# A change to a kernel

A Trainium2 kernel in Tile for eight cores. Each change is traced through the code before it is run; then its result is given, and at the end why.

## The inputs

From the reference program:

~~~python
D_MODEL = 1024
BATCH = 1
SEQ = 1024
DEPTH = 1
N_MEM = 256
D_MIX = D_MODEL
POOL_WIDTH = D_MIX // 4
POOL_WINDOWS = (2, 4, 8, 16)
POOL_GROUP = POOL_WIDTH // 4
CONV_WIDTH = D_MIX // 4
CONV_KSIZE = 31
NSA_WIDTH = D_MIX - POOL_WIDTH - CONV_WIDTH
HEAD_DIM = 64
N_HEADS = NSA_WIDTH // HEAD_DIM
N_KV = 2
Q_PER_KV = N_HEADS // N_KV
KV_WIDTH = N_KV * HEAD_DIM
CMP_LEN = 32
CMP_STRIDE = 16
CMP_HIDDEN = 256
SEL_BLOCK = 64
N_SELECT = 16
WINDOW = 512
Q_BLOCK = 128
N_BRANCH = 3
N_BUCKETS = 32
MAX_EXACT = 16
MAX_DISTANCE = 128
XA_HEADS = 4
XA_HEAD_DIM = D_MODEL // XA_HEADS
D_FF = 4 * D_MODEL
EPS = 1e-6
NEG_INF = -1e30
FORCE = 1e30
IN_SPLITS = (POOL_WIDTH, 2 * CONV_WIDTH, NSA_WIDTH, 6 * KV_WIDTH, N_HEADS * N_BRANCH)
D_IN = POOL_WIDTH + 2 * CONV_WIDTH + NSA_WIDTH + 6 * KV_WIDTH + N_HEADS * N_BRANCH
kernel_name = 'hybrid_pool_conformer_nsa_decoder'
~~~

The reference program's inputs, by name, type and shape, before any split over the cores:

~~~text
x: bfloat16 [1, 1024, 1024]
mem: bfloat16 [1, 256, 1024]
rel_bias: bfloat16 [32, 8]
mix_pre_g: bfloat16 [1, 1024]
mix_post_g: bfloat16 [1, 1024]
w_in: bfloat16 [1, 1024, 2072]
pool_w: bfloat16 [1, 4, 64, 64]
pool_scale: bfloat16 [1, 256]
conv_w: bfloat16 [1, 31, 256]
conv_b: bfloat16 [1, 256]
conv_ln_g: bfloat16 [1, 256]
conv_ln_b: bfloat16 [1, 256]
conv_pw: bfloat16 [1, 256, 256]
cmp_k_pos: bfloat16 [1, 32, 64]
cmp_k_w1: bfloat16 [1, 2048, 256]
cmp_k_w2: bfloat16 [1, 256, 64]
cmp_v_pos: bfloat16 [1, 32, 64]
cmp_v_w1: bfloat16 [1, 2048, 256]
cmp_v_w2: bfloat16 [1, 256, 64]
w_out: bfloat16 [1, 1024, 1024]
xa_pre_g: bfloat16 [1, 1024]
xa_post_g: bfloat16 [1, 1024]
mem_g: bfloat16 [1, 1024]
xa_wq: bfloat16 [1, 1024, 1024]
xa_wk: bfloat16 [1, 1024, 1024]
xa_wv: bfloat16 [1, 1024, 1024]
xa_wo: bfloat16 [1, 1024, 1024]
mlp_pre_g: bfloat16 [1, 1024]
mlp_post_g: bfloat16 [1, 1024]
mlp_w1: bfloat16 [1, 1024, 4096]
mlp_w2: bfloat16 [1, 4096, 1024]
~~~

## The kernel

This version passes the check below. Parts that the changes do not touch are left out, as marked.

~~~python
import contextlib
import itertools
import math
import numpy as np
import ml_dtypes
from concourse import bass, mybir
BF = mybir.dt.bfloat16
F32 = mybir.dt.float32
ACT = mybir.ActivationFunctionType
ALU = mybir.AluOpType
AX = mybir.AxisListType
NEG = -1e30
EPS = 1e-6
# ... lines 14 to 20 stand in the diff
    large = 16 + (np.log(nf / np.float32(16)) / np.float32(math.log(128 / 16)) * np.float32(16)).astype(np.int32)
    return np.where(n < 16, n, np.minimum(large, 31))
def _onehot(dist):
    b = _bucket(dist)
# ... lines 25 to 32 left out
def kernel(tc, ins, outs):
    nc = tc.nc
    bf16 = ml_dtypes.bfloat16
    P = 128
    GRP = [list(range(8))]
    ident = np.eye(128, dtype=np.float32)
    anti = ident[::-1].copy()
# ... lines 40 to 49 left out
    win = np.repeat(np.array([2, 4, 8, 16], np.float32), 64)
    rbase = 1.0 / win
    rfirst = 1.0 / np.minimum(t1[None, :], win[:, None])
    rc_tab = np.stack([rfirst] + [np.repeat(rbase[:, None], 128, 1)] * 7)
# ... lines 54 to 63 left out
    g_ = lambda n: ins[n][0]
    x, mem, out = ins["x"][0], ins["mem"][0], outs[0][0]
    mm = nc.tensor.matmul
    tr = nc.tensor.transpose
    V, A, G, S = nc.vector, nc.scalar, nc.gpsimd, nc.sync
    with contextlib.ExitStack() as top:
        pid = S.partition_id()
        pidv = V.partition_id()
        keep = top.enter_context(tc.sbuf_pool(name="keep", bufs=1))
        wbig = top.enter_context(tc.sbuf_pool(name="wbig", bufs=2))
        psH = top.enter_context(tc.psum_pool(name="psH", bufs=1))
        psO = top.enter_context(tc.psum_pool(name="psO", bufs=1))
        psGs = contextlib.ExitStack()
        psG = psGs.enter_context(tc.psum_pool(name="psG", bufs=3))
        G_ = lambda: psG.tile([P, 1024], F32, name="G")
        Hb = psH.tile([P, 1024], BF, name="H")
        turn = [0]
        def H_():
            turn[0] ^= 1
            return Hb[:, 512 * turn[0]:512 * turn[0] + 512]
        O_ = lambda: psO.tile([P, 512], F32, name="O")
        def GB_():
            return G_()[:].bitcast(BF)
        early = contextlib.ExitStack()
        ep = early.enter_context(tc.sbuf_pool(name="ep", bufs=1, side="right"))
        e2 = early.enter_context(tc.sbuf_pool(name="e2", bufs=2, side="right"))
        e3 = early.enter_context(tc.sbuf_pool(name="e3", bufs=3, side="right"))
        e4 = early.enter_context(tc.sbuf_pool(name="e4", bufs=4, side="right"))
        pws = contextlib.ExitStack()
        pw = pws.enter_context(tc.sbuf_pool(name="pw", bufs=1))
        gB = pw.tile([P, 1024], BF, name="gB")
        A.dma_start(out=gB[:], in_=ins["mix_pre_g"][0:1, :].broadcast_to([P, 1024]))
        cst = keep.tile([P, 512], BF, name="cst")
        A.dma_start(out=cst[:], in_=d_c128[:, :])
        I, J, M3, SW = (cst[:, 128 * i:128 * i + 128] for i in range(4))
        xo = keep.tile([P, 1024], BF, name="xo")
        xh = pw.tile([32, 1024], BF, name="xh")
        S.dma_start(out=xo[:], in_=x[bass.ds(pid * 128, 128), :])
        prev = S.snap((pid + 7) % 8)
        S.dma_start(out=xh[:], in_=x.rearrange("(r q) d -> r q d", q=128)[bass.ds(prev, 1), 96:128, :].rearrange("a q d -> q (a d)"))
        w_in = g_("w_in").rearrange("(k p) n -> p k n", p=P)
        win_t = pw.tile([P, 8, 2072], BF, name="win_t")
        def load_w(c0, c1, k0=0, k1=8):
# ... lines 107 to 110 left out
        A.dma_start(out=e33[:], in_=d_c33[:, :])
        rb = ep.tile([33, 8], BF, name="rb")
        vec = pw.tile([64, 128], BF, name="vec")
        vec2 = ep.tile([24, 128], BF, name="vec2")
        cw = g_("conv_w")
        A.dma_start(out=vec[0:31, :], in_=cw[:, 0:128])
        A.dma_start(out=vec[31:62, :], in_=cw[:, 128:256])
        PSC, G_XA, G_MEM, G_MLP = 62, 64, 72, 80
        flag = ep.tile([P, 1], F32, name="flag")
        load_w(768, 1280)
        load_w(2048, 2072)
        S.dma_start(out=flag[:], in_=d_flag[bass.ds(pid, 1), :, :].rearrange("a p b -> p (a b)"))
        wz = keep.tile([P, 128], BF, name="wz")
        V.memset(wz[:], 0.0)
        nhalf = keep.tile([P, 1], F32, name="nhalf")
        G.memset(nhalf[:], -0.5)
        G.memset(rb[:], NEG)
        A.dma_start(out=rb[0:32, :], in_=ins["rel_bias"][:, :])
        A.dma_start(out=vec[62:64, :], in_=g_("pool_scale").rearrange("(a b) -> a b", b=128))
        warm = ep.tile([P, 1], F32, name="warm")
        A.activation(warm[:], nhalf[:], ACT.Exp)
        def spin(n):
            t = G_()
            for _ in range(n):
                mm(t[:, 0:512].rearrange("p (a b) -> p a b", a=4), lhsT=wz[:, 0:128], rhs=wz[:].unsqueeze(1).broadcast_to([P, 4, 128]), start=True, stop=True)
        def zero(t2d):
# ... lines 137 to 143 stand in the diff
        kc = [ep.tile([P, 64], BF, name=f"kc{g}") for g in range(2)]
        zero(kvall[:, 0:7, :].rearrange("p a b -> p (a b)"))
        zero(kf[0][:])
        zero(kf[1][:])
# ... lines 148 to 150 left out
        def rstd_of(ss, n, pool, name, parts=P):
            r = pool.tile([parts, 1], F32, name=name)
            G.tensor_scalar(r[:], ss, 1.0 / n, EPS, op0=ALU.mult, op1=ALU.add)
            G.tensor_tensor(r[:], r[:], nhalf[0:parts, :], op=ALU.pow)
            return r
        junk = ep.tile([P, 1024], BF, name="junk")
        ssx = ep.tile([P, 1], F32, name="ssx")
        ssh = ep.tile([32, 1], F32, name="ssh")
        A.activation(junk[:], xo[:], ACT.Square, accum_out=ssx[:])
        A.activation(junk[0:32, :], xh[:], ACT.Square, accum_out=ssh[:])
        rx = rstd_of(ssx[:], 1024, ep, "rx")
        rh = rstd_of(ssh[:], 1024, ep, "rh", 32)
        xn = pw.tile([P, 1024], BF, name="xn")
        xhn = pw.tile([32, 1024], BF, name="xhn")
        V.tensor_tensor(xn[:], xo[:], gB[:], op=ALU.mult)
        spin(16)
        vecT = keep.tile([P, 88], F32, name="vecT")
        for i in range(2):
            V.tensor_scalar(xn[:, 512 * i:512 * i + 512], xn[:, 512 * i:512 * i + 512], rx[:], None, op0=ALU.mult)
        hT = ep.tile([P, 8, 160], BF, name="hT")
        for i in range(2):
            tx = GB_()
            for k in range(4):
                kk = 4 * i + k
                tr(tx[:, 128 * k:128 * k + 128], xn[:, 128 * kk:128 * kk + 128], I)
            dst, src = hT[:, 4 * i:4 * i + 4, 32:160], tx[:, 0:512].rearrange("p (k t) -> p k t", t=128)
            if i == 0:
                V.tensor_copy(dst, src)
            else:
                A.copy(dst, src)
        vt = GB_()
        tr(vt[:, 0:64], vec[:, :], I[0:64, 0:64])
        V.tensor_copy(vecT[:, 0:64], vt[:, 0:64])
        bw = G_()
# ... lines 185 to 190 left out
        S.dma_start(out=wrow[:, :], in_=wsb[:])
        kvs = ep.tile([P, 512], BF, name="kvs")
        kv = G_()
        for k in range(8):
            for s, c0 in enumerate((1536, 1792)):
                mm(kv[:, 128 * s:128 * s + 128], lhsT=win_t[:, k, c0:c0 + 128], rhs=hT[:, k, 32:160], start=(k == 0 and s == 0), stop=(k == 7 and s == 1))
            mm(kv[:, 512:768].rearrange("p (a b) -> p a b", a=2), lhsT=hT[:, k, 32:160],
               rhs=win_t[:, k, 1536:2048].rearrange("p (a b) -> p a b", a=2)[:, :, 128:256], start=(k == 0), stop=(k == 7))
# ... lines 199 to 205 stand in the diff
        gather(kvall[:, 7:15, :], kvs[:], 0)
        mark = ep.tile([1, 1], F32, name="mark")
        sent = G.memset(mark[:], 0.0)
        G.memset(qpad[64:65, 0:4, :], 1.0)
        G.memset(qpad[0:1, 4:8, :], 1.0)
        for g in range(2):
            zero(kw[g][:])
            zero(kc[g][:])
        zero(callt[:, 0:7, :].rearrange("p a b -> p (a b)"))
        bdp = [ep.tile([P, 128], BF, name=f"bdp{b}") for b in range(2)]
        for b in range(2):
            zero(bdp[b][:])
        onesr = ep.tile([1, 128], BF, name="onesr")
        G.memset(onesr[:], 2.0)
        V.tensor_tensor(xhn[:], xh[:], gB[0:32, :], op=ALU.mult)
        V.tensor_scalar(xhn[:], xhn[:], rh[:], flag[0:32, :], op0=ALU.mult, op1=ALU.mult)
        th = GB_()
        for k in range(8):
            tr(th[:, 32 * k:32 * k + 32], xhn[:, 128 * k:128 * k + 128], I[0:32, 0:32])
        V.tensor_copy(hT[:, :, 0:32], th[:, 0:256].rearrange("p (k t) -> p k t", t=32))
        def after(dma, other):
            tc.add_manual_dep(dma.ins, other.ins.name, mybir.DependencyInfo(mybir.DependencyClass.Sync, mybir.DependencyReason.DATA), reason="queue order")
            return dma
        for g, row in ((0, 64), (1, 0)):
            S.dma_start(out=kf[g][row:row + 1, :], in_=d_mtab[:, bass.ds(pid * 128, 1024)])
            S.dma_start(out=kw[g][row:row + 1, :], in_=d_mtab[:, bass.ds(pid * 128 + 384, 640)])
        near = ep.tile([P, 8, 256], BF, name="near")
        after(S.dma_start(out=near[:], in_=bass.AP(wrow[:, :].tensor, 0, [[1, 128], [384, 8], [1, 256]])), sent)
        load_w(1280, 1536)
        posr = ep.tile([32, 128], BF, name="posr")
        cw1 = [ep.tile([P, 16, 256], BF, name=f"cw1{i}") for i in range(2)]
        cw2 = [ep.tile([P, 2, 64], BF, name=f"cw2{i}") for i in range(2)]
        for i, n in enumerate(("k", "v")):
            S.dma_start(out=posr[16 * i:16 * i + 16, :], in_=g_(f"cmp_{n}_pos").rearrange("(a b) d -> a (b d)", b=2))
        for i, n in enumerate(("k", "v")):
            S.dma_start(out=cw1[i][:], in_=g_(f"cmp_{n}_w1").rearrange("(c p) n -> p c n", p=P))
            S.dma_start(out=cw2[i][:], in_=g_(f"cmp_{n}_w2").rearrange("(c p) n -> p c n", p=P))
        load_w(0, 768, 0, 4)
        load_w(0, 768, 4, 8)
        for i, n in enumerate(["xa_pre_g", "mem_g", "mlp_pre_g"]):
            S.dma_start(out=vec2[8 * i:8 * i + 8, :], in_=g_(n).rearrange("(a b) -> a b", b=128))
        rc = ep.tile([P, 2, 128], F32, name="rc")
        S.dma_start(out=rc[:].rearrange("p a b -> p (a b)"), in_=d_rc[bass.ds(pid, 1), :, :].rearrange("a p b -> p (a b)"))
        pw_ = g_("pool_w")
        for b in range(2):
            S.dma_start(out=bdp[b][0:64, 0:64], in_=pw_[2 * b])
            S.dma_start(out=bdp[b][64:128, 64:128], in_=pw_[2 * b + 1])
        cb = ep.tile([1, 256], BF, name="cb")
        S.dma_start(out=cb[:], in_=ins["conv_b"][:, :])
        for g, row in ((0, 64), (1, 0)):
            S.dma_start(out=kc[g][row:row + 1, :], in_=d_ctab[:, bass.ds(pid * 8, 64)])
        diag = ep.tile([P, 2, 31, 128], BF, name="diag")
        def tap(eng, i):
            b, t = divmod(i, 31)
            if eng is A:
                A.activation(diag[:, b, t, :], I, ACT.Copy, scale=vecT[:, i:i + 1])
            else:
                eng.tensor_scalar(diag[:, b, t, :], I, vecT[:, i:i + 1], None, op0=ALU.mult)
        oq = G_()
        for j in range(4):
            for k in range(8):
                for g in range(2):
                    c0 = 768 + 256 * g + 64 * j
# ... lines 269 to 281 left out
        def compress_keys():
            okc = G_()
            for i in range(2):
                for k in range(8):
                    mm(okc[:, 160 * i:160 * i + 160], lhsT=win_t[:, k, 1280 + 128 * i:1408 + 128 * i], rhs=hT[:, k, :], start=(k == 0), stop=(k == 7))
                if i == 0:
                    yield
            okc3 = okc[:, 0:320].rearrange("p (i t) -> p i t", i=2)
            kcT = ep.tile([P, 2, 160], BF, name="kcT")
            kp = ep.tile([P, 2, 2, 160], BF, name="kp")
            A.copy(kcT[:], okc3)
            V.tensor_copy(kp[0:64, :, 0, :], okc3[0:64])
            V.tensor_copy(kp[64:128, :, 1, 0:159], okc3[64:128, :, 1:160])
            yield
            mm(okc[:, 512:832], lhsT=SW, rhs=kcT[:].rearrange("p i t -> p (i t)"), start=True, stop=True)
            okw3 = okc[:, 512:832].rearrange("p (i t) -> p i t", i=2)
            A.copy(kp[0:64, :, 1, :], okw3[0:64])
            V.tensor_copy(kp[64:128, :, 0, 0:159], okw3[64:128, :, 1:160])
            yield
            tp = GB_()
            tr(tp[:, 0:32], posr[:, :], I[0:32, 0:32])
            posT = ep.tile([P, 32], BF, name="posT")
            V.tensor_copy(posT[:], tp[:, 0:32])
            for i in range(2):
                for c8 in range(2):
                    o_ = 16 + 16 * c8
                    for g in range(2):
                        src = kp[:, i, g, o_:o_ + 128].rearrange("p (b c h) -> p c b h", c=8, h=2)[:, :, :, 0]
                        V.tensor_tensor(blk[:, i, 8 * c8:8 * c8 + 8, 8 * g:8 * g + 8], src,
                                        posT[:, 16 * i + 8 * c8:16 * i + 8 * c8 + 8].unsqueeze(2).broadcast_to([P, 8, 8]), op=ALU.add)
            yield
        def projections():
            pu = G_()
            for b in range(2):
                for k in range(8):
                    mm(pu[:, 160 * b:160 * b + 160], lhsT=win_t[:, k, 128 * b:128 * b + 128], rhs=hT[:, k, :], start=(k == 0), stop=(k == 7))
                A.copy(us[b][:], pu[:, 160 * b:160 * b + 160])
                yield
            for b in range(2):
                pa = G_()
                for hf, c0 in enumerate((256 + 128 * b, 512 + 128 * b)):
                    for k in range(8):
                        mm(pa[:, 160 * hf:160 * hf + 160], lhsT=win_t[:, k, c0:c0 + 128], rhs=hT[:, k, :], start=(k == 0), stop=(k == 7))
                    if hf == 0:
                        yield
                tg = e2.tile([P, 160], F32, name="tg")
                A.activation(tg[:], pa[:, 160:320], ACT.Tanh, scale=0.5)
                V.scalar_tensor_tensor(hc[:, b, :], tg[:], 1.0, pa[:, 0:160], op0=ALU.add, op1=ALU.mult)
                yield
        def compress():
            oh = G_()
            for i in range(2):
                for hh in range(2):
                    c0 = 32 * i + 16 * hh
                    for c in range(16):
                        mm(oh[:, c0:c0 + 16], lhsT=cw1[i][:, c, 128 * hh:128 * hh + 128], rhs=blk[:, i, c, :], start=(c == 0), stop=(c == 15))
                    yield
            z = ep.tile([P, 64], F32, name="z")
            z2 = ep.tile([P, 64], F32, name="z2")
            V.tensor_copy(z[:], oh[:, 0:64])
            V.tensor_tensor(z2[:], z[:], z[:], op=ALU.mult)
            V.tensor_scalar(z2[:], z2[:], 0.044715, 1.0, op0=ALU.mult, op1=ALU.add)
            V.tensor_tensor(z2[:], z2[:], z[:], op=ALU.mult)
            A.activation(z2[:], z2[:], ACT.Tanh, scale=math.sqrt(2 / math.pi))
            yield
            hid = ep.tile([P, 64], BF, name="hid")
            V.scalar_tensor_tensor(hid[:], z2[:], 1.0, z[:], op0=ALU.add, op1=ALU.mult)
            yield
            o = G_()
            for i in range(2):
                for g in range(2):
                    for hh in range(2):
                        c0 = 32 * i + 16 * hh + 8 * g
                        mm(o[64 * g:64 * g + 64, 8 * i:8 * i + 8], lhsT=cw2[i][:, hh, :], rhs=hid[:, c0:c0 + 8], start=(hh == 0), stop=(hh == 1))
            A.mul(cs[:], o[:, 0:16], 0.5)
            gather(callt[:, 7:15, :], cs[:], 1)
            yield
        def pool_mix():
            dfs = []
            for b in range(2):
                s = [us[b]]
                for i in range(2 + 2 * b):
                    d = 1 << i
                    n = ep.tile([P, 160], F32, name=f"s{i}")
                    lo = (2 << i) - 1
                    V.tensor_tensor(n[:, lo:160], s[-1][:, lo:160], s[-1][:, lo - d:160 - d], op=ALU.add)
                    s.append(n)
                mean = e2.tile([P, 128], F32, name="mean")
                V.tensor_tensor(mean[0:64, :], s[-2][0:64, 32:160], rc[0:64, b, :], op=ALU.mult)
                V.tensor_tensor(mean[64:128, :], s[-1][64:128, 32:160], rc[64:128, b, :], op=ALU.mult)
                df = e2.tile([P, 128], BF, name="df")
                V.tensor_tensor(df[:], mean[:], us[b][:, 32:160], op=ALU.subtract)
                dfs.append(df)
                yield
            op_ = G_()
            for b in range(2):
                mm(op_[:, 128 * b:128 * b + 128], lhsT=bdp[b][:], rhs=dfs[b][:], start=True, stop=True)
                A.activation(mixT[:, b, :], op_[:, 128 * b:128 * b + 128], ACT.Copy, scale=vecT[:, PSC + b:PSC + b + 1])
            yield
        def conv_mix():
# ... lines 382 to 396 left out
            G.tensor_scalar(rl[:], mv[:, 1:2], 4.0 * EPS, None, op0=ALU.add)
            G.tensor_tensor(rl[:], rl[:], nhalf[:], op=ALU.pow)
            yield
            cv = e2.tile([P, 256], F32, name="cv")
            V.tensor_scalar(cv[:], ocv[:, 0:256], mv[:, 0:1], rl[:], op0=ALU.subtract, op1=ALU.mult)
            V.tensor_tensor(cv[:], cv[:], lng[:], op=ALU.mult)
            V.tensor_tensor(cv[:], cv[:], lnb[:], op=ALU.add)
            th2 = e2.tile([P, 256], F32, name="cv")
            A.activation(th2[:], cv[:], ACT.Tanh, scale=0.5)
            yield
            sl = ep.tile([P, 256], BF, name="sl")
            V.scalar_tensor_tensor(sl[:], th2[:], 1.0, cv[:], op0=ALU.add, op1=ALU.mult)
            yield
            tsl = GB_()
            for b in range(2):
                tr(tsl[:, 128 * b:128 * b + 128], sl[:, 128 * b:128 * b + 128], I)
            slT = ep.tile([P, 256], BF, name="slT")
            V.tensor_copy(slT[:], tsl[:, 0:256])
            yield
            opw = G_()
            for b in range(2):
                for k in range(2):
# ... lines 419 to 471 stand in the diff
            v = t[:].rearrange("p (k n) -> p k n", k=ap.shape[1])
            S.dma_start(out=v, in_=ap)
            return v
        def wload2(n, pool=wbig):
            v = g_(n).rearrange("(k p) n -> p k n", p=P)
            return [wload(pool, v[:, 4 * i:4 * i + 4, :]) for i in range(2)]
        wout = wload2("w_out")
        gpost = []
        def load_post(n):
            t = keep.tile([P, 1024], BF, name=n)
            S.dma_start(out=t[:], in_=ins[n][0:1, :].broadcast_to([P, 1024]))
            gpost.append(t)
        load_post("mix_post_g")
        def drain(g):
# ... lines 486 to 489 left out
        def rel(dst, p0, p1, c0, first, n):
            V.tensor_copy(dst, kvall[p0:p1, bass.ds(pidv + first, n), c0:c0 + 128])
        for g in range(2):
            r = slice(64 * g, 64 * g + 64)
# ... lines 494 to 502 left out
        O = O_()
        ocs = ep.tile([P, 512], F32, name="ocs")
        class Unit:
# ... lines 506 to 530 left out
            def scale(self):
# ... lines 532 to 534 left out
            def transposes(self):
                self.pt = e3.tile([P, 1024], BF, name="pt")
                for r in range(self.n):
                    tr(Hb[:, 128 * r:128 * r + 128], self.p[:, 128 * r:128 * r + 128], I)
                c = 512 if self.br == 0 else 256
                V.tensor_copy(self.pt[:, 0:c], Hb[:, 0:c])
                A.copy(self.pt[:, c:128 * self.n], Hb[:, c:128 * self.n])
# ... lines 542 to 549 left out
        class CmpUnit:
# ... lines 551 to 578 left out
            def scale(self):
                G.tensor_tensor(rcp[:, 0, :], rcp[:, 0, :], gate[:, 0, :], op=ALU.mult)
                G.tensor_tensor(self.p[:], self.p[:], rcp[:, 0, :].unsqueeze(2).broadcast_to([P, 8, 64]), op=ALU.mult)
            def transposes(self):
                t = H_()
                p2 = self.p[:].rearrange("p h j -> p (h j)")
                for i in range(4):
                    tr(t[:, 128 * i:128 * i + 128], p2[:, 128 * i:128 * i + 128], I)
                self.pt = ep.tile([P, 512], BF, name="pct")
                V.tensor_copy(self.pt[:], t[:])
            def pv(self):
                o = G_()
                for h in range(8):
                    r = slice(64 * (h % 2), 64 * (h % 2) + 64)
                    c0 = 512 * (h % 2) + 64 * (h // 2)
                    mm(o[:, c0:c0 + 64], lhsT=self.pt[r, 128 * (h // 2):128 * (h // 2) + 128], rhs=self.vc[r, 64 * (h // 4):64 * (h // 4) + 64], start=True, stop=True)
                for hf in range(2):
                    A.copy(ocs[:].rearrange("p (a b d) -> p b a d", b=2, d=64)[:, hf], o[:, 512 * hf:512 * hf + 256].rearrange("p (a d) -> p a d", d=64))
        def half_out(g):
            V.tensor_tensor(onat[:, 256 * g:256 * g + 256], O[:, 256 * g:256 * g + 256], ocs[:, 256 * g:256 * g + 256], op=ALU.add)
            tt = H_()
            for i in range(2):
                tr(tt[:, 128 * i:128 * i + 128], onat[:, 256 * g + 128 * i:256 * g + 128 * i + 128], I)
            V.tensor_copy(mixT[:, 4 + 2 * g:6 + 2 * g, :].rearrange("p a b -> p (a b)"), tt[:, 0:256])
        units = [Unit(h, br) for h in range(8) for br in range(2)]
        for f, w in zip(units[0::2], units[1::2]):
# ... lines 605 to 611 stand in the diff
                at(0).score()
            if at(3):
                at(3).recip()
                at(3).scale()
# ... lines 616 to 621 left out
            if at(5):
                at(5).pv()
            for _ in range(3 if i < 14 else 1):
# ... lines 625 to 634 stand in the diff
        early.close()
        lp = top.enter_context(tc.sbuf_pool(name="lp", bufs=1, side="right", reuse_waits="tile"))
        lp2 = top.enter_context(tc.sbuf_pool(name="lp2", bufs=2, side="right", reuse_waits="tile"))
        load_post("mlp_post_g")
        w1s = wload(lp, g_("mlp_w1").rearrange("(k p) n -> p k n", p=P))
# ... lines 640 to 645 stand in the diff
        MB_ = lambda: M_()[:].bitcast(BF)
        def spin(n, lhsT, rhs):
            t = M_()
            for _ in range(n):
                mm(t[:], lhsT=lhsT, rhs=rhs, start=True, stop=True)
        def postnorm(s, g, res, name):
            jk = lp2.tile([P, 1024], BF, name="jk")
            ss = lp.tile([P, 2], F32, name="ss" + name)
            yg = lp2.tile([P, 1024], F32, name="yg")
            for i in range(2):
                c = slice(512 * i, 512 * i + 512)
                A.activation(jk[:, c], s[i][:], ACT.Square, scale=1.0 / 32, accum_out=ss[:, i:i + 1])
                V.tensor_tensor(yg[:, c], s[i][:], g[:, c], op=ALU.mult)
            r = lp.tile([P, 1], F32, name="r" + name)
            G.tensor_scalar(r[:], ss[:, 0:1], ss[:, 1:2], EPS, op0=ALU.add, op1=ALU.add)
            G.tensor_tensor(r[:], r[:], nhalf[:], op=ALU.pow)
            xb = lp.tile([P, 1024], BF, name="xb" + name)
            for i in range(4):
                c = slice(256 * i, 256 * i + 256)
                V.scalar_tensor_tensor(xb[:, c], yg[:, c], r[:], res[:, c], op0=ALU.mult, op1=ALU.add)
            return xb, yg, r
        def prestd(xf, name):
            jk = lp2.tile([P, 1024], BF, name="jk")
# ... lines 669 to 689 stand in the diff
                mm(s[n][:], lhsT=mixT[:, k, :], rhs=wout[k // 4][:, k % 4, 512 * n:512 * n + 512], start=(k == 0), stop=False)
        for n in range(2):
            for k in (6, 7):
# ... lines 693 to 703 stand in the diff
        rq = prestd(x1, "a")
# ... lines 705 to 727 stand in the diff
            V.tensor_reduce(mx[:, h:h + 1], s, axis=AX.X, op=ALU.max)
            V.tensor_tensor(mx[:, h:h + 1], mx[:, h:h + 1], nrq[:], op=ALU.mult)
            A.activation(px[:, c], s, ACT.Exp, bias=mx[:, h:h + 1], scale=rq[:], accum_out=sx[:, h:h + 1])
        def xa_norm(h):
            c = slice(256 * h, 256 * h + 256)
            V.reciprocal(sx[:, h:h + 1], sx[:, h:h + 1])
            V.tensor_scalar(px[:, c], px[:, c], sx[:, h:h + 1], None, op0=ALU.mult)
            t = MB_()
# ... lines 736 to 776 stand in the diff
        def mlp(cc):
            for q in range(NQ):
                inc = cc.remote_dma_broadcast_einops(xall[q][:].rearrange("p r k t -> p r (k t)"), xT2[:, q].rearrange("p k t -> p (k t)"),
                                                     remote_sem=cc.sems[q], repeat="R p f -> S p R f")
                cc.wait_inc(cc.sems[q], inc, acquire=[xall[q][:]])
            def hidden(q):
                h = lp2.tile([P, 4, 8 * TC], BF, name="hid")
                for i in range(2):
                    s = M_()
                    for j in range(2):
                        for k in range(8):
                            c0 = 256 * i + 128 * j
                            mm(s[:, 256 * j:256 * j + 256], lhsT=w1s[:, k, c0:c0 + 128], rhs=xall[q][:, :, k, :], start=(k == 0), stop=(k == 7))
                    rr = lp2.tile([P, 512], F32, name="rr")
                    A.activation(rr[:], s[:], ACT.Relu)
                    V.tensor_tensor(h[:, 2 * i:2 * i + 2, :].rearrange("p a b -> p (a b)"), rr[:], rr[:], op=ALU.mult)
                return h
            def partial(q, h):
                ys = lp2.tile([P, 8, 8, TC], BF, name="ys")
                for c2 in range(4):
                    o = M_()
                    for c in range(2):
                        ct = 2 * c2 + c
                        for k in range(4):
                            mm(o[:, 256 * c:256 * c + 256], lhsT=w2s[:, k, 128 * ct:128 * ct + 128], rhs=h[:, k, :], start=(k == 0), stop=(k == 3))
                    src = o[:].rearrange("p (c r t) -> p r c t", c=2, r=8)
                    dst = ys[:, :, 2 * c2:2 * c2 + 2, :]
                    if c2 % 2:
                        A.copy(dst, src)
                    else:
                        V.tensor_copy(dst, src)
# ... lines 808 to 837 stand in the diff
            ms2 = lp.tile([P, 1], F32, name="ms2")
            A.activation(jk[:], x2[:], ACT.Square, scale=1.0 / 32, accum_out=ms2[:])
            er4 = lp.tile([P, 1], F32, name="er4")
            G.tensor_scalar(ms2[:], ms2[:], EPS, None, op0=ALU.add)
            G.tensor_tensor(er4[:], ms2[:], ms2[:], op=ALU.mult)
            G.tensor_scalar(er4[:], er4[:], EPS, None, op0=ALU.mult)
            h1 = hidden(1)
            partial(0, h0)
# ... lines 846 to 857 stand in the diff
~~~

## The check

Each version is built for the chip and then run in the instruction-level simulator with its race detector on. The run must end, and the outputs must be finite and agree with the reference within bounds. A version can fail by a data race, a semaphore race, a deadlock, NaN or inf, wrong values, a read of memory that it has not written, or a refusal by the build. The simulator fills memory that was never written with NaN and refuses most reads of bytes that still belong to an earlier tile. Tile gives a tile its slot at its first write; tiles of one tag take their slots in the order in which the code first writes them, while other ready work may be reordered; a deadlock over slots is found when the kernel is built.

## Change 1, to the kernel above

~~~diff
--- before.py
+++ after.py
@@ -14,7 +14,10 @@
 ALL8 = ("core_a", "core_b", "hbm")
 def input_shard_spec():
     cols = (None, None, ALL8)
-    return {"xa_wk": cols, "xa_wv": cols, "mlp_w1": cols, "mlp_w2": (None, ALL8, None)}
+    head = ("core_a", "core_b")
+    hcols = (None, None, head)
+    return {"xa_wq": hcols, "xa_wk": hcols, "xa_wv": hcols, "xa_wo": (None, head, None), "mem": (None, "hbm", None),
+            "mlp_w1": cols, "mlp_w2": (None, ALL8, None)}
 def _bucket(n):
     n = np.maximum(n, 0)
     nf = np.maximum(n, 1).astype(np.float32)
@@ -137,7 +140,8 @@
             G.memset(t2d.bitcast(F32), 0.0)
         kvall = ep.tile([P, 15, 512], BF, name="kvall")
         callt = ep.tile([P, 15, 16], BF, name="callt")
-        mall = keep.tile([P, 8, 512], BF, name="mall")
+        mallA = keep.tile([P, 8, 1024], BF, name="mallA")
+        mallB = keep.tile([P, 8, 1024], BF, name="mallB")
         qpad = ep.tile([P, 8, 128], BF, name="qpad")
         kf = [ep.tile([P, 1024], BF, name=f"kf{g}") for g in range(2)]
         kw = [ep.tile([P, 640], BF, name=f"kw{g}") for g in range(2)]
@@ -199,7 +203,7 @@
         A.copy(kvs[:, 0:256], kv[:, 0:256])
         V.tensor_copy(kvs[:, 256:512], kv[:, 512:768])
         c1 = contextlib.ExitStack()
-        cc = c1.enter_context(tc.collective(replica_groups=GRP, shared_outs=[kvall[:, 7:15, :], callt[:, 7:15, :], mall[:]], sems=3))
+        cc = c1.enter_context(tc.collective(replica_groups=GRP, shared_outs=[kvall[:, 7:15, :], callt[:, 7:15, :], mallA[:], mallB[:]], sems=4))
         def gather(dst, src, i):
             inc = cc.remote_dma_broadcast_einops(dst, src, remote_sem=cc.sems[i], repeat="R p f -> S p R f")
             cc.wait_inc(cc.sems[i], inc, acquire=[dst])
@@ -419,53 +423,70 @@
                     mm(opw[:, 128 * b:128 * b + 128], lhsT=pwt[:, k, 128 * b:128 * b + 128], rhs=slT[:, 128 * k:128 * k + 128], start=(k == 0), stop=(k == 1))
             A.mul(mixT[:, 2:4, :].rearrange("p a b -> p (a b)"), opw[:, 0:256], 0.5)
             yield
-        mT = ep.tile([P, 8, 256], BF, name="mT")
-        ms = ep.tile([P, 512], BF, name="ms")
-        memt = ep.tile([P, 2, 1024], BF, name="memt")
-        wkv = ep.tile([P, 2, 8, 128], BF, name="wkv")
+        mT = ep.tile([P, 8, 128], BF, name="mT")
+        kvT = ep.tile([P, 2, 2, 128], BF, name="kvT")
+        wqT = ep.tile([P, 2, 1024], BF, name="wqT")
+        msA = ep.tile([P, 8, 128], BF, name="msA")
+        msB = ep.tile([P, 1024], BF, name="msB")
+        memt = ep.tile([P, 1024], BF, name="memt")
+        wkv = ep.tile([P, 3, 8, 256], BF, name="wkv")
+        woh = ep.tile([P, 2, 1024], BF, name="woh")
         lng = ep.tile([P, 256], BF, name="lng")
         lnb = ep.tile([P, 256], BF, name="lnb")
         S.dma_start(out=lng[:], in_=ins["conv_ln_g"][0:1, :].broadcast_to([P, 256]))
         S.dma_start(out=lnb[:], in_=ins["conv_ln_b"][0:1, :].broadcast_to([P, 256]))
         pwt = ep.tile([P, 2, 256], BF, name="pwt")
         S.dma_start(out=pwt[:], in_=g_("conv_pw").rearrange("(k p) n -> p k n", p=P))
-        S.dma_start(out=memt[:], in_=mem.rearrange("(a p) d -> p a d", p=P))
-        S.dma_start(out=wkv[:, 0], in_=g_("xa_wk").rearrange("(k p) n -> p k n", p=P))
-        S.dma_start(out=wkv[:, 1], in_=g_("xa_wv").rearrange("(k p) n -> p k n", p=P))
+        S.dma_start(out=memt[:], in_=mem)
+        for i, n in enumerate(("xa_wk", "xa_wv", "xa_wq")):
+            S.dma_start(out=wkv[:, i], in_=g_(n).rearrange("(k p) n -> p k n", p=P))
+        S.dma_start(out=woh[:], in_=g_("xa_wo").rearrange("(k p) n -> p k n", p=P))
         def memkv():
             vt = GB_()
             tr(vt[:, 0:24], vec2[:, :], I[0:24, 0:24])
             V.tensor_copy(vecT[:, 64:88], vt[:, 0:24])
-            rms = []
-            for a in range(2):
-                ssm = e2.tile([P, 1], F32, name="ssm")
-                A.activation(junk[:], memt[:, a, :], ACT.Square, accum_out=ssm[:])
-                rms.append(rstd_of(ssm[:], 1024, e2, "rm"))
-                yield
-            for a in range(2):
-                mn = memt[:, a, :]
-                V.tensor_scalar(mn, mn, rms[a][:], None, op0=ALU.mult)
+            ssm = e2.tile([P, 1], F32, name="ssm")
+            A.activation(junk[:], memt[:], ACT.Square, accum_out=ssm[:])
+            rm = rstd_of(ssm[:], 1024, e2, "rm")
+            yield
+            G.tensor_scalar(memt[:], memt[:], rm[:], None, op0=ALU.mult)
+            for i in range(2):
                 for hf in range(2):
-                    yield
                     t = GB_()
                     for k in range(4):
-                        kk = 4 * hf + k
-                        tr(t[:, 128 * k:128 * k + 128], mn[:, 128 * kk:128 * kk + 128], I)
-                    V.tensor_tensor(mT[:, 4 * hf:4 * hf + 4, 128 * a:128 * a + 128], t[:, 0:512].rearrange("p (k t) -> p k t", k=4),
-                                    vecT[:, G_MEM + 4 * hf:G_MEM + 4 * hf + 4].unsqueeze(2).broadcast_to([P, 4, 128]), op=ALU.mult)
-            yield
+                        tr(t[:, 128 * k:128 * k + 128], wkv[:, 2, 4 * hf + k, 128 * i:128 * i + 128], I)
+                    (A.copy if hf else V.tensor_copy)(wqT[:, i, 512 * hf:512 * hf + 512], t[:, 0:512])
+                    yield
+            for hf in range(2):
+                t = GB_()
+                for k in range(4):
+                    kk = 4 * hf + k
+                    tr(t[:, 128 * k:128 * k + 128], memt[:, 128 * kk:128 * kk + 128], I)
+                V.tensor_tensor(mT[:, 4 * hf:4 * hf + 4, :], t[:, 0:512].rearrange("p (k t) -> p k t", k=4),
+                                vecT[:, G_MEM + 4 * hf:G_MEM + 4 * hf + 4].unsqueeze(2).broadcast_to([P, 4, 128]), op=ALU.mult)
+                yield
+            for w in range(2):
+                om = G_()
+                for i in range(2):
+                    for k in range(8):
+                        mm(om[:, 128 * i:128 * i + 128], lhsT=wkv[:, w, k, 128 * i:128 * i + 128], rhs=mT[:, k, :], start=(k == 0), stop=(k == 7))
+                A.copy(kvT[:, w].rearrange("p i t -> p (i t)"), om[:, 0:256])
+                yield
             om = G_()
             for k in range(8):
-                mm(om[:, 0:256], lhsT=wkv[:, 0, k, :], rhs=mT[:, k, :], start=(k == 0), stop=(k == 7))
-            A.copy(ms[:, 0:256], om[:, 0:256])
-            yield
-            for a in range(2):
-                om = G_()
-                for k in range(8):
-                    mm(om[:, 0:128], lhsT=mT[:, k, 128 * a:128 * a + 128], rhs=wkv[:, 1, k, :], start=(k == 0), stop=(k == 7))
-                V.tensor_copy(ms[:, 256 + 128 * a:384 + 128 * a], om[:, 0:128])
-                yield
-            gather(mall[:], ms[:], 2)
+                for i in range(2):
+                    mm(om[:, 128 * k:128 * k + 128], lhsT=wqT[:, i, 128 * k:128 * k + 128], rhs=kvT[:, 0, i, :], start=(i == 0), stop=(i == 1))
+            V.tensor_tensor(msA[:], om[:].rearrange("p (k t) -> p k t", k=8),
+                            vecT[:, G_XA:G_XA + 8].unsqueeze(2).broadcast_to([P, 8, 128]), op=ALU.mult)
+            gather(mallA[:], msA[:].rearrange("p k t -> p (k t)"), 2)
+            yield
+            om = G_()
+            for n in range(2):
+                for i in range(2):
+                    mm(om[:, 512 * n:512 * n + 512], lhsT=kvT[:, 1, i, :], rhs=woh[:, i, 512 * n:512 * n + 512], start=(i == 0), stop=(i == 1))
+            A.copy(msB[:, 0:512], om[:, 0:512])
+            V.tensor_copy(msB[:, 512:1024], om[:, 512:1024])
+            gather(mallB[:], msB[:], 3)
             yield
         def wload(pool, ap):
             t = pool.tile([P, 4096], BF, name="w")
@@ -605,7 +626,7 @@
             w.full = f
         units.append(CmpUnit())
         NU = len(units)
-        filler = itertools.chain(compress_keys(), compress(), projections(), pool_mix(), conv_mix(), memkv())
+        filler = itertools.chain(compress_keys(), compress(), projections(), memkv(), pool_mix(), conv_mix())
         for i in range(NU + 5):
             at = lambda d: units[i - d] if 0 <= i - d < NU else None
             if at(0):
@@ -625,10 +646,7 @@
                 next(filler, None)
         drain(filler)
         pws.close()
-        wp = top.enter_context(tc.sbuf_pool(name="wp", bufs=4, reuse_waits="tile"))
-        wq = wload2("xa_wq", wp)
         load_post("xa_post_g")
-        wo = wload2("xa_wo", wp)
         half_out(0)
         half_out(1)
         c1.close()
@@ -640,6 +658,8 @@
         w2t = lp.tile([P, 4096], BF, name="w2")
         w2s = w2t[:].rearrange("p (k n) -> p k n", k=4)
         S.dma_start(out=w2s, in_=g_("mlp_w2").rearrange("(k p) n -> p k n", p=P))
+        for k in range(8):
+            G.tensor_scalar(w1s[:, k, :], w1s[:, k, :], vecT[:, G_MLP + k:G_MLP + k + 1], None, op0=ALU.mult)
         psGs.close()
         psM = top.enter_context(tc.psum_pool(name="psM", bufs=6, reuse_waits="tile"))
         M_ = lambda: psM.tile([P, 512], F32, name="M")
@@ -669,21 +689,16 @@
             ss = lp.tile([P, 1], F32, name="pss" + name)
             A.activation(jk[:], xf[:], ACT.Square, accum_out=ss[:])
             return rstd_of(ss[:], 1024, lp, "pr" + name)
-        def scaled_transposes(xb, gcol, dst_of):
+        def transposes(xb, dst_of):
             for hf in range(2):
                 t = MB_()
                 for k in range(4):
                     kk = 4 * hf + k
                     tr(t[:, 128 * k:128 * k + 128], xb[:, 128 * kk:128 * kk + 128], I)
-                for k in range(4):
-                    kk = 4 * hf + k
+                for i, cp in enumerate((V.tensor_copy, A.copy)):
+                    kk = 4 * hf + 2 * i
                     dst, view = dst_of(kk)
-                    src = view(t[:, 128 * k:128 * k + 128])
-                    col = vecT[:, gcol + kk:gcol + kk + 1]
-                    if kk % 2 == 0:
-                        V.tensor_scalar(dst, src, col, None, op0=ALU.mult)
-                    else:
-                        A.activation(dst, src, ACT.Copy, scale=col)
+                    cp(dst, view(t[:, 256 * i:256 * i + 256]))
         s = [M_(), M_()]
         for k in (0, 1, 2, 3, 4, 5):
             for n in range(2):
@@ -693,11 +708,16 @@
                 mm(s[n][:], lhsT=mixT[:, k, :], rhs=wout[k // 4][:, k % 4, 512 * n:512 * n + 512], start=False, stop=(k == 7))
         xb, yg, r = postnorm(s, gpost[0], xo, "a")
         xT = lp.tile([P, 8, 128], BF, name="xT")
-        scaled_transposes(xb, G_XA, lambda k: (xT[:, k, :], lambda a: a))
-        oq = [M_(), M_()]
-        for k in range(8):
-            for j in range(8):
-                mm(oq[j // 4][:, 128 * (j % 4):128 * (j % 4) + 128], lhsT=wq[k // 4][:, k % 4, 128 * j:128 * j + 128], rhs=xT[:, k, :], start=(k == 0 and j % 4 == 0), stop=(k == 7 and j % 4 == 3))
+        transposes(xb, lambda k: (xT[:, k:k + 2, :].rearrange("p k t -> p (k t)"), lambda a: a))
+        xs = [M_(), M_()]
+        def xa_score(n, k):
+            mm(xs[n][:].rearrange("p (r t) -> p r t", r=4), lhsT=xT[:, k, :], rhs=mallA[:, 4 * n:4 * n + 4, 128 * k:128 * k + 128], start=(k == 0), stop=(k == 7))
+        for k in range(4):
+            for n in range(2):
+                xa_score(n, k)
+        for n in range(2):
+            for k in range(4, 8):
+                xa_score(n, k)
         spin(12, mixT[:, 7, :], wout[1][:, 3, 0:512])
         x1 = lp.tile([P, 1024], F32, name="x1")
         V.scalar_tensor_tensor(x1[:], yg[:], r[:], xo[:], op0=ALU.mult, op1=ALU.add)
@@ -705,23 +725,11 @@
         nrq = lp.tile([P, 1], F32, name="nrq")
         G.tensor_scalar(nrq[:], rq[:], -1.0 / 16, None, op0=ALU.mult)
         G.tensor_scalar(rq[:], rq[:], 1.0 / 16, None, op0=ALU.mult)
-        qx = lp.tile([P, 8, 128], BF, name="qx")
-        qf = qx[:].rearrange("p a b -> p (a b)")
-        V.tensor_copy(qf[:, 0:256], oq[0][:, 0:256])
-        A.copy(qf[:, 256:512], oq[0][:, 256:512])
-        V.tensor_copy(qf[:, 512:768], oq[1][:, 0:256])
-        A.copy(qf[:, 768:1024], oq[1][:, 256:512])
         mx = lp.tile([P, 4], F32, name="mx")
         sx = lp.tile([P, 4], F32, name="sx")
         px = lp.tile([P, 1024], BF, name="px")
         pxT = lp.tile([P, 1024], BF, name="pxT")
-        ox = lp.tile([P, 8, 128], BF, name="ox")
-        xs, ov, y = {}, {}, []
-        def xa_score(h):
-            if h % 2 == 0:
-                xs[h // 2] = M_()
-            for k in range(2):
-                mm(xs[h // 2][:, 256 * (h % 2):256 * (h % 2) + 256], lhsT=qx[:, 2 * h + k, :], rhs=mall[:, 2 * h + k, 0:256], start=(k == 0), stop=(k == 1))
+        y = []
         def xa_soft(h):
             s = xs[h // 2][:, 256 * (h % 2):256 * (h % 2) + 256]
             c = slice(256 * h, 256 * h + 256)
@@ -736,41 +744,28 @@
             for i in range(2):
                 tr(t[:, 128 * i:128 * i + 128], px[:, 256 * h + 128 * i:256 * h + 128 * i + 128], I)
             V.tensor_copy(pxT[:, c], t[:, 0:256])
-        def xa_pv(h):
-            if h % 2 == 0:
-                ov[h // 2] = M_()
-            o = ov[h // 2][:, 256 * (h % 2):256 * (h % 2) + 256]
-            for b in range(2):
-                for a in range(2):
-                    mm(o[:, 128 * b:128 * b + 128], lhsT=mall[:, 2 * h + b, 256 + 128 * a:384 + 128 * a], rhs=pxT[:, 256 * h + 128 * a:256 * h + 128 * a + 128], start=(a == 0), stop=(a == 1))
-            A.copy(ox[:, 2 * h:2 * h + 2, :].rearrange("p a b -> p (a b)"), o)
         def xa_out(h):
             if h == 0:
                 y.extend([O_(), M_()])
             for k in (2 * h, 2 * h + 1):
                 for n in range(2):
-                    mm(y[n][:], lhsT=ox[:, k, :], rhs=wo[k // 4][:, k % 4, 512 * n:512 * n + 512], start=(k == 0), stop=(k == 7))
-        for h in range(4):
-            xa_score(h)
-        for h in range(7):
+                    mm(y[n][:], lhsT=pxT[:, 128 * k:128 * k + 128], rhs=mallB[:, k, 512 * n:512 * n + 512], start=(k == 0), stop=(k == 7))
+        for h in range(6):
             if h < 4:
                 xa_soft(h)
             if 0 <= h - 1 < 4:
                 xa_norm(h - 1)
             if 0 <= h - 2 < 4:
-                xa_pv(h - 2)
-            if 0 <= h - 3 < 4:
-                xa_out(h - 3)
+                xa_out(h - 2)
         xb, yg, r = postnorm(y, gpost[1], x1, "b")
         NQ = 4
         TC = P // NQ
         xT2 = lp.tile([P, NQ, 8, TC], BF, name="xT2")
-        scaled_transposes(xb, G_MLP, lambda k: (xT2[:, :, k, :], lambda a: a.rearrange("p (q t) -> p q t", q=NQ)))
-        spin(24, ox[:, 7, :], wo[1][:, 3, 0:512])
+        transposes(xb, lambda k: (xT2[:, :, k:k + 2, :], lambda a: a.rearrange("p (k q t) -> p q k t", k=2, q=NQ)))
+        spin(10, pxT[:, 896:1024], mallB[:, 7, 0:512])
         xall = [lp.tile([P, 8, 8, TC], BF, name=f"xall{q}") for q in range(NQ)]
         yin = [lp.tile([P, 8, 8, TC], BF, name=f"yin{q}") for q in range(NQ)]
         oallt = lp.tile([P, 8, 1024], BF, name="oallt")
-        oall = [oallt[TC * q:TC * q + TC] for q in range(NQ)]
         xo3 = lp.tile([P, 1024], BF, name="xo3")
         gp2 = gpost[2]
         x2 = lp.tile([P, 1024], F32, name="x2")
@@ -808,30 +803,36 @@
                 inc = cc.remote_dma_broadcast_einops(yin[q][:].rearrange("p r c t -> p r (c t)"), ys[:].rearrange("p r c t -> p r (c t)"),
                                                      remote_sem=cc.sems[NQ + q], rearrange="R p S f -> S p R f")
                 cc.wait_inc(cc.sems[NQ + q], inc, acquire=[yin[q][:]])
-            def finish(q):
+            def reduce(q, t):
                 rows = slice(TC * q, TC * q + TC)
                 o = M_()
                 for r_ in range(8):
                     mm(o[:, 0:256], lhsT=I, rhs=yin[q][:, r_].rearrange("p c t -> p (c t)"), start=(r_ == 0), stop=(r_ == 7))
                 yr = lp2.tile([P, 256], BF, name="yr")
                 V.tensor_copy(yr[:], o[:, 0:256])
+                for ct in range(8):
+                    c0 = 128 * (ct % 4)
+                    tr(t[ct // 4][rows, c0:c0 + 128], yr[:, TC * ct:TC * ct + TC], I)
+            def finish(q0, q1, t, i):
+                rows = slice(TC * q0, TC * q1)
                 jk = lp2.tile([P, 1024], BF, name="jk")
                 ss = lp2.tile([P, 2], F32, name="ssq")
                 yg = lp2.tile([P, 1024], F32, name="yg")
-                t = MB_()
-                for ct in range(8):
-                    tr(t[rows, 128 * ct:128 * ct + 128], yr[:, TC * ct:TC * ct + TC], I)
                 for hf in range(2):
-                    cs_ = slice(512 * hf, 512 * hf + 512)
-                    A.activation(jk[rows, cs_], t[rows, cs_], ACT.Square, scale=1.0 / 32, accum_out=ss[rows, hf:hf + 1])
-                    V.tensor_tensor(yg[rows, cs_], t[rows, cs_], gp2[rows, cs_], op=ALU.mult)
+                    for eng, h in ((A, hf), (V, 1 - hf)):
+                        cs_ = slice(512 * h, 512 * h + 512)
+                        src = t[h][rows, 0:512]
+                        if eng is A:
+                            A.activation(jk[rows, cs_], src, ACT.Square, scale=1.0 / 32, accum_out=ss[rows, h:h + 1])
+                        else:
+                            V.tensor_tensor(yg[rows, cs_], src, gp2[rows, cs_], op=ALU.mult)
                 r = lp2.tile([P, 1], F32, name="rfin")
                 G.tensor_scalar(r[rows, :], ss[rows, 0:1], ss[rows, 1:2], er4[rows, :], op0=ALU.add, op1=ALU.add)
                 G.tensor_tensor(r[rows, :], r[rows, :], nhalf[rows, :], op=ALU.pow)
                 V.scalar_tensor_tensor(xo3[rows, :], yg[rows, :], r[rows, :], x2[rows, :], op0=ALU.mult, op1=ALU.add)
-                inc = cc.remote_dma_broadcast_einops(oall[q], xo3[rows, :], remote_sem=cc.sems[2 * NQ + q], repeat="R p f -> S p R f")
-                cc.wait_inc(cc.sems[2 * NQ + q], inc, acquire=[oall[q]])
-                S.dma_start(out=out.rearrange("(r q t) n -> q t r n", r=8, q=NQ)[q], in_=oall[q])
+                inc = cc.remote_dma_broadcast_einops(oallt[rows], xo3[rows, :], remote_sem=cc.sems[2 * NQ + i], repeat="R p f -> S p R f")
+                cc.wait_inc(cc.sems[2 * NQ + i], inc, acquire=[oallt[rows]])
+                S.dma_start(out=out.rearrange("(r p) n -> p r n", r=8)[rows], in_=oallt[rows])
             h0 = hidden(0)
             V.scalar_tensor_tensor(x2[:], yg[:], r[:], x1[:], op0=ALU.mult, op1=ALU.add)
             jk = lp2.tile([P, 1024], BF, name="jk")
@@ -846,12 +847,16 @@
             h2 = hidden(2)
             partial(1, h1)
             h3 = hidden(3)
+            tA = [Hb[:, 0:512], O_()[:].bitcast(BF)]
+            reduce(0, tA)
             partial(2, h2)
-            finish(0)
+            reduce(1, tA)
             partial(3, h3)
-            finish(1)
-            finish(2)
-            spin(10, h3[:, 0, 0:128], h3[:, 0:2, :])
-            finish(3)
-        with tc.collective(replica_groups=GRP, shared_outs=[t_[:] for t_ in xall + yin] + [oallt[:]], sems=3 * NQ) as cc2:
+            reduce(2, tA)
+            finish(0, 3, tA, 0)
+            tB = [MB_(), MB_()]
+            spin(8, h3[:, 0, 0:128], h3[:, 0:2, :])
+            reduce(3, tB)
+            finish(3, 4, tB, 1)
+        with tc.collective(replica_groups=GRP, shared_outs=[t_[:] for t_ in xall + yin] + [oallt[:]], sems=2 * NQ + 2) as cc2:
             mlp(cc2)
~~~

### Trace

1. The hunks in order.
 - Shard spec: `xa_wq`, `xa_wk`, `xa_wv`, `xa_wo` split four ways, `mem` two ways.
 - `mall` (keep) becomes `mallA` and `mallB`, each `[P, 8, 1024]` BF.
 - First collective: `shared_outs` and `sems` 3 -> 4.
 - `memkv`: new ep tiles, folded products, two gathers.
 - `filler` order: `memkv()` before the pool and conv parts.
 - `wp` pool with `wq`, `wo` removed.
 - `w1s` scaled by `G_MLP` columns on G.
 - `transposes` without scaling; `xT`, `xs`, `xa_score`, `xa_out` rewritten, `xa_pv` gone.
 - `xT2` and `spin` operands changed; `oall` removed.
 - `reduce` and `finish(q0, q1, t, i)`; second collective `sems` 12 -> 10.

2. Sharding. Do slots line up? Before, slot 2h+k of `mall` held columns 128(2h+k), so rank equals the index over (core_a, core_b, hbm). Now head = rank // 2 and the memory half = rank % 2, so slot 2h+half holds head h and half `half`. `mem` per core is `[128, 1024]`, matching `memt`. `wkv[:, i]` is `[P, 8, 256]`, and 256 columns are one head. `woh` is `[P, 2, 1024]` from 256 rows. This closes.

3. Products in `memkv`. `wqT[:, i, d]` holds wq transposed: trip i=0, hf=0, k=0 transposes `wkv[:, 2, 0, 0:128]`; the last takes `wkv[:, 2, 7, 128:256]` to `wqT[:, 1, 896:1024]`. `kvT[:, w, i, :]` is `[j, t]`. The A product contracts j over i=0,1 with `start=(i == 0)`, giving `[d, t]` for block k at columns 128k. Does a later `start` in the same bank spoil an earlier group? The Trainium skill's PSUM page says that `first_mm` clears bits, not data, and each group is finished before the next starts. That closes. `G_XA` = 64 names `vecT[:, 64:72]`, written at the head of `memkv` from `vec2` rows 0 to 7.

4. The B product: `lhsT=kvT[:, 1, i, :]`, `rhs=woh[:, i, ...]` gives `[t, n]`, 512 columns per bank. `A.copy` reads bank 0 of the tile and `V.tensor_copy` bank 1. Both gathers send `[P, 1024]` to `[P, 8, 1024]`; `cc.sems[2]` and `cc.sems[3]` exist with `sems=4`, one increment each. No semaphore is shared.

5. New engine operands. `G.tensor_scalar(memt[:], ...)` and the eight on `w1s[:, k, :]` touch SBUF only, which GPSIMD may. `vecT` columns 80 to 87 are written before, inside the drained filler. Legal.

6. Late attention. `xs[n]` takes `mallA[:, 4n:4n+4, 128k:128k+128]`: 4 x 128 = 512 columns, one bank. Head h reads `xs[h // 2]` at 256(h % 2), that is ranks 2h and 2h+1. `xa_out(h)` uses `pxT` block k with `mallB[:, k, ...]`, k = 2h, 2h+1; start at k=0, stop at k=7. The loop of 6 reaches `xa_out(3)` at h=5. Closes.

7. `transposes`: hf=0 gives kk = 0 and 2, hf=1 gives 4 and 6. For `xT2` the destination is `[P, 4, 2, 32]` and the source view `p q k t` has the same shape. Closes.

8. Tail. `reduce(q, tA)` writes partitions 32q to 32q+31 of `Hb[:, 0:512]` and of an `O_()` tile; q = 0, 1, 2 fill rows 0:96, then `finish(0, 3, tA, 0)` reads rows 0:96. `tB` is two M tiles for rows 96:128. In `finish`, hf=0 has A on `t[0]` and V on `t[1]`; hf=1 swaps, so all columns are read once by each. Banks: psH 1, psO 1, psM 6. Semaphores 0..3, 4..7, 8 and 9 fit ten. The output slice `[rows]` of "p r n" matches `oallt[rows]`. Closes.

9. Space. Does growth fit while `pw`, `keep`, `wbig` and the right-hand early pools are all open? `wp` opened only after `pws.close()`, so its removal frees nothing in that phase. Growth: `keep` 32768 - 8192 = +24576. The ep group before was 4096 + 1024 + 4096 + 4096 = 13312; after it is `mT` 2048, `kvT` 1024, `wqT` 4096, `msA` 2048, `msB` 2048, `memt` 2048, `wkv` 12288, `woh` 4096 = 29696, +16384. Together +40960 bytes per partition.

10. Left side in bytes.
 - `pw`: `gB` 2048, `xh` 2048, `win_t` 33152, `vec` 256, `xn` 2048, `xhn` 2048 = 41600 (fewer partitions still take the bytes everywhere).
 - `wbig`: 2 x 8192 = 16384.
 - `keep`: `mallA` and `mallB` 32768, `cst` 1024, `xo` 2048, `wz` 256, `vecT` 352, three post gains 6144 = 42592.
 Sum 100576.

11. Right side, printed tiles only.
 - `kvall` 15360, `callt` 480, `qpad` 2048, `kf` 4096, `kw` 2560, `kc` 256, `junk` 2048, `hT` 2560, `kvs` 1024: 30432.
 - `bdp` 512, `onesr` 256, `near` 4096, `posr` 256, `cw1` 16384, `cw2` 512, `rc` 1024, `cb` 512, `diag` 15872, `vec2` 256: 39680.
 - `kcT` 640, `kp` 1280, `posT` 64, `z`, `z2`, `hid` 640, `s0` to `s3` 2560, `sl` and `slT` 1024, `lng` and `lnb` 1024, `pwt` 1024, `ocs` 2048, `pct` 1024: 11328.
 - New group 29696.
 - `e2`: `tg` 1280, `mean` 1024, `df` 512, `cv` 2048 = 4864. `e3`: `pt` 3 x 2048 = 6144.
 Sum 30432 + 39680 + 11328 + 29696 + 4864 + 6144 = 122144.

12. Total 100576 + 122144 = 222720 bytes. The Trainium skill's SBUF page gives 224 KiB active and about 208 KiB usable after the descriptor scratch: 212992. The printed tiles alone exceed that by 9728. Without the change the same sum is 181760, leaving 31232 for the unprinted tiles, so the passing version agrees with this count.

13. Could the sum overstate? Each of these has its own tag, so its own slots, and the pools are open together until `pws.close()`. `us`, `blk`, `onat`, `mixT`, the units' `p` and the value tiles also take bytes in this phase, and their allocations are not printed. Even were the full 229376 bytes usable, only 6656 would remain: `mixT` 2048, `blk` 1024, `onat` 1024, `us` and `hc` at least 1280 and one `p` of 2048 (as BF) take 7424. The one escape would be an allocator that overlays distinct tags of open pools.

14. Weighing. Data flow, flags, slots of the gathers and semaphores close. The early-phase SBUF total does not: 40960 bytes are added where the removed `wp` pool gave no relief. An over-full SBUF is met at build, ahead of any run. The forecast is a refusal for lack of space, with doubt only over how pools are packed.

Verdict before the run: the build refuses it (chance of passing: 27 in 100).

### Result

The version was refused by the build.

~~~text
ValueError: Not enough space for pool "pw" with 45.625 kb per partition, max_allocated=0 in MemoryType.SB. There was 7.78125 kb per partition left
Pool allocated at kernel.py:96
~~~

## Trying a fix

Steps 9 and 12 found it: "pw" needs 45.625 kb, 7.78125 kb is left, so 38752 bytes are missing of the 40960 added. Disjoint lifetimes must share slots: `cw1`, the memory weights and `wout` in `wbig`; `memt`, `mT`, `msA`, `msB` in dead `pw` slots.

~~~diff
--- before.py
+++ after.py
@@ -238,5 +238,5 @@
         load_w(1280, 1536)
         posr = ep.tile([32, 128], BF, name="posr")
-        cw1 = [ep.tile([P, 16, 256], BF, name=f"cw1{i}") for i in range(2)]
+        cw1 = [wbig.tile([P, 16, 256], BF, name="w") for i in range(2)]
         cw2 = [ep.tile([P, 2, 64], BF, name=f"cw2{i}") for i in range(2)]
         for i, n in enumerate(("k", "v")):
@@ -341,4 +341,5 @@
                         mm(oh[:, c0:c0 + 16], lhsT=cw1[i][:, c, 128 * hh:128 * hh + 128], rhs=blk[:, i, c, :], start=(c == 0), stop=(c == 15))
                     yield
+            load_mem()
             z = ep.tile([P, 64], F32, name="z")
             z2 = ep.tile([P, 64], F32, name="z2")
@@ -424,12 +425,14 @@
             A.mul(mixT[:, 2:4, :].rearrange("p a b -> p (a b)"), opw[:, 0:256], 0.5)
             yield
-        mT = ep.tile([P, 8, 128], BF, name="mT")
+        mT = pw.tile([P, 8, 128], BF, name="xh")
         kvT = ep.tile([P, 2, 2, 128], BF, name="kvT")
         wqT = ep.tile([P, 2, 1024], BF, name="wqT")
-        msA = ep.tile([P, 8, 128], BF, name="msA")
-        msB = ep.tile([P, 1024], BF, name="msB")
-        memt = ep.tile([P, 1024], BF, name="memt")
-        wkv = ep.tile([P, 3, 8, 256], BF, name="wkv")
-        woh = ep.tile([P, 2, 1024], BF, name="woh")
+        msA = pw.tile([P, 8, 128], BF, name="xhn")
+        msB = pw.tile([P, 1024], BF, name="xn")
+        memt = pw.tile([P, 1024], BF, name="gB")
+        wkv = wbig.tile([P, 2, 8, 256], BF, name="w")
+        wqo = wbig.tile([P, 4096], BF, name="w")
+        wqh = wqo[:, 0:2048].rearrange("p (k n) -> p k n", k=8)
+        woh = wqo[:, 2048:4096].rearrange("p (k n) -> p k n", k=2)
         lng = ep.tile([P, 256], BF, name="lng")
         lnb = ep.tile([P, 256], BF, name="lnb")
@@ -439,7 +442,7 @@
         S.dma_start(out=pwt[:], in_=g_("conv_pw").rearrange("(k p) n -> p k n", p=P))
         S.dma_start(out=memt[:], in_=mem)
-        for i, n in enumerate(("xa_wk", "xa_wv", "xa_wq")):
-            S.dma_start(out=wkv[:, i], in_=g_(n).rearrange("(k p) n -> p k n", p=P))
-        S.dma_start(out=woh[:], in_=g_("xa_wo").rearrange("(k p) n -> p k n", p=P))
+        def load_mem():
+            for n, dst in (("xa_wk", wkv[:, 0]), ("xa_wv", wkv[:, 1]), ("xa_wq", wqh), ("xa_wo", woh)):
+                S.dma_start(out=dst, in_=g_(n).rearrange("(k p) n -> p k n", p=P))
         def memkv():
             vt = GB_()
@@ -455,5 +458,5 @@
                     t = GB_()
                     for k in range(4):
-                        tr(t[:, 128 * k:128 * k + 128], wkv[:, 2, 4 * hf + k, 128 * i:128 * i + 128], I)
+                        tr(t[:, 128 * k:128 * k + 128], wqh[:, 4 * hf + k, 128 * i:128 * i + 128], I)
                     (A.copy if hf else V.tensor_copy)(wqT[:, i, 512 * hf:512 * hf + 512], t[:, 0:512])
                     yield
@@ -497,5 +500,4 @@
             v = g_(n).rearrange("(k p) n -> p k n", p=P)
             return [wload(pool, v[:, 4 * i:4 * i + 4, :]) for i in range(2)]
-        wout = wload2("w_out")
         gpost = []
         def load_post(n):
@@ -646,4 +648,5 @@
                 next(filler, None)
         drain(filler)
+        wout = wload2("w_out")
         pws.close()
         load_post("xa_post_g")
~~~

The patch frees 16384 bytes of `cw1`, 16384 of the weights and 8192 of four small tiles: 40960 against 38752 missing, 2208 to spare. Tag `w` is first written in the order `cw1`, weights, `wout`, each after the last traced reads of the tiles before, so no slot cycle is expected. Risks are a left-out use of a shared tile, slots shared by tiles of 32 and 128 partitions, and a second fault, in the late-phase space or the tail, that the refusal hid. Chance of passing: 72 in 100.

The patched version passed the check.

The run confirms that the shared slots give back enough SBUF and that no slot cycle or late space fault follows; the patched version was not run on a chip. The patch cures the fault and keeps every part of the change. It gives up overlap: the loads of `wout` now stand after `drain(filler)` in the code and wait for the last reads of the memory weights in their slots, and the loads of the memory weights wait for the last `cw1` matmuls. No run tested the four small tiles in `pw` slots apart from the `wbig` sharing, but by count that sharing alone frees 32768 bytes, 5984 short of what the message asks.

## Why change 1 failed

Pools that are open together must fit one partition together, and in them tiles of distinct tags, placed without `offset=`, take distinct bytes even where their lifetimes do not meet. That all open pools share the partition is read from the two sizes in the message, which names only the pool that no longer fitted.

Before the change the same early pools fitted, with 2208 bytes over by this count, because `mall` and the `memkv` tiles were small. Removing `wp` gave this phase nothing back, since it was opened only after `pws.close()`.

On a chip. The build refuses this version, so no program exists and nothing reaches a chip.

The trace in hindsight. Right cause. Steps 9 and 12 decided it.

Step 10 is false in "Sum 100576": its list of `pw` holds 41600 bytes, but the message gives 45.625 kb, 46720. Its arithmetic holds, so 5120 bytes of `pw` stand in left-out lines. Its `keep` list also omits the small printed tile `nhalf`.

Step 11's groups recount correctly, but its list omits printed small tiles such as `flag` and `rb` in `ep` and `ssm` in `e2`.

Step 12's excess of 9728 counts only the listed tiles and is thus a lower bound; the message's shortfall is 38752 bytes. The refusal settles step 13's doubt: distinct tags of open pools were not overlaid. The patched version got its space by giving tiles one tag, where Tile makes the later tile wait for the earlier one's last use.

To carry over. When a change adds or enlarges tiles, add the bytes of all pools open at the same time, each tag placed without `offset=` at its largest tile times its `bufs`, and credit a removed pool only if it was open in that phase.
